# A change to a kernel

A Trainium2 kernel in raw Bass. Each change is traced through the code before it is run; then its result is given, and at the end why.

## The inputs

From the reference program:

~~~python
D_MODEL = 1024
BATCH = 1
SEQ = 256
DEPTH = 2
GRID_W = 64
CTX_LEN = 256
HEAD_DIM = 64
N_HEADS_TOTAL = D_MODEL // HEAD_DIM
A_HEADS = N_HEADS_TOTAL // 2
A_KV_HEADS = A_HEADS // 4
A_REP = A_HEADS // A_KV_HEADS
B_HEADS = N_HEADS_TOTAL // 4
C_HEADS = N_HEADS_TOTAL // 4
DIFF_DIM = HEAD_DIM // 2
WIN_H_MAX = 8
WIN_W = 16
Q_BLOCK = 128
FFN_DIM = ((8 * D_MODEL // 3 + 127) // 128) * 128
ROPE_THETA = 10000.0
EPS = 1e-6
IN_SIZES = (A_HEADS * HEAD_DIM, A_KV_HEADS * HEAD_DIM, A_KV_HEADS * HEAD_DIM,
            B_HEADS * HEAD_DIM, B_HEADS * HEAD_DIM, B_HEADS * HEAD_DIM,
            C_HEADS * HEAD_DIM, C_HEADS * HEAD_DIM, C_HEADS * HEAD_DIM)
IN_COLS = A_HEADS * HEAD_DIM + 2 * A_KV_HEADS * HEAD_DIM + 3 * B_HEADS * HEAD_DIM + 3 * C_HEADS * HEAD_DIM
N_META = 16
BLOCK = 128
N_PAD = BLOCK - N_META
FOX_HEADS = 8
FOX_HEAD_DIM = D_MODEL // 16
FOX_WIDTH = FOX_HEADS * FOX_HEAD_DIM
GLA_HEADS = 4
GLA_WIDTH = D_MODEL // 2
GLA_DK = GLA_DV // 2
def setup_inputs(seed=0):
    out = dict(first_inputs(seed))
    for name, value in second_inputs(seed + 1).items():
        if name != "x":
            out[name + "_2"] = value
    return out
def setup_inputs(seed=0):
    import zlib
    import numpy as np
    out = dict(_drawn_inputs(seed))
    spreads = {}
    factors = {'g_norm1': 8.0,
     'gq_a': 8.0,
     'gk_a': 8.0,
     'gq_b': 8.0,
     'gk_b': 8.0,
     'rpb_b': 8.0,
     'gq_c': 8.0,
     'gk_c': 8.0,
     'lambda_q1': 6.446,
     'lambda_k1': 5.477,
     'lambda_q2': 5.983,
     'lambda_k2': 3.208,
     'g_subln': 22.815,
     'g_norm2': 5.505,
     'conv_b': 5.971,
     'g_gla_out_2': 95.966,
     'g_post_ffn1_2': 24.032,
     'g_pre_ffn2_2': 22.549,
     'g_post_ffn2_2': 45.577,
     'w_alpha_up_2': 4.149,
     'b_alpha_2': 8.0,
     'b_f_2': 64.0,
     'g_pre_ffn1_2': 8.0,
     'g_pre_mix_2': 8.0,
     'g_post_mix_2': 26.657}
    for name, (base, spread) in spreads.items():
        noise = np.random.default_rng([zlib.crc32(name.encode()), seed]).standard_normal(out[name].shape)
        drawn = base * np.exp(spread * noise) if base else spread * noise
        out[name] = __import__('jax').numpy.asarray(drawn.astype(out[name].dtype))
    for name, factor in factors.items():
        out[name] = (out[name] * factor).astype(out[name].dtype)
    return out
~~~

## The kernel

This version passes the check below. Parts that the changes do not touch are left out, as marked.

~~~python
import math
from contextlib import ExitStack
import numpy as np
import concourse.bass as bass
from concourse import mybir
F32 = mybir.dt.float32
F32R = mybir.dt.float32r
I32 = mybir.dt.int32
ALU = mybir.AluOpType
ACT = mybir.ActivationFunctionType
AX = mybir.AxisListType
P = 128
D = 1024
KT = D // P
FT = 22
TX = 256
TC = 256
T1 = TX + TC
NMETA = 16
T2 = NMETA + TX
EPS = 1e-6
NEG = -1e30
RING = 4
CH = KT * P
ADA_RING = 4
AHEAD = 3
GROUP = 3
X0 = T1 - TX
X2 = X0 - NMETA
BANK = 512
# ... lines 31 to 36 stand in the diff
MIX_DENSE, MIX = 41, 49
FIRST_GV, FIRST_FV, FIRST_FQK, FIRST_GR, FIRST_GATE = 5, 9, 13, 21, 25
Z_AT, DIAG_AT, EDGE_AT, LEV_AT, FOX_AT, GLA_AT, SILU_AT = 4, 6, 9, 10, 16, 18, 31
FOX_PER, FOX_END = (3, 2), (12, 20)
_ROWS1 = (("b_ada", 48), ("g_norm1", 8), ("g_norm2", 8), ("conv_w", 132), ("conv_b", 44), ("gq_a", 1), ("gk_a", 1),
          ("gq_b", 1), ("gk_b", 1), ("gq_c", 1), ("gk_c", 1), ("g_subln", 1), ("lambda_q1", 1), ("lambda_k1", 1),
          ("lambda_q2", 1), ("lambda_k2", 1))
# ... lines 44 to 47 left out
    for rows in (_ROWS1, _ROWS2):
        for layer in range(2):
            for name, count in rows:
                at[name, layer] = n
                n += count
    return at, -(-n // P) * P
def mix_order():
# ... lines 55 to 60 stand in the diff
    def over(self, base, d):
        return self.i * (self.unroll // d) + (base + self.k) // d
def steps(eng, n, unroll, peel=0):
    turns = n // unroll
    if turns - peel < 2:
        peel = turns
    for i in range(peel):
        for k in range(unroll):
            yield Step(i, k, unroll)
    if turns > peel:
        with eng.Fori(peel, turns) as i:
            for k in range(unroll):
                yield Step(i, k, unroll)
    for k in range(n - turns * unroll):
        yield Step(turns, k, unroll)
class Stage:
    def __init__(self, name, source, n, tiles, n0, g0):
        self.name, self.source, self.n, self.tiles, self.n0, self.g0 = name, source, n, tiles, n0, g0
# ... lines 79 to 102 left out
def build_program(nc, io):
    stages, n_chunks = plan()
    row, n_rows = vector_rows()
    ctx = ExitStack()
    with ctx:
# ... lines 108 to 117 left out
        base = nc.sbuf_base - slab_bytes if nc.sbuf_base >= slab_bytes else 0
        xT = sb("xT", [P, KT, T1])
        hH = sb("hH", [P, KT, T1], F32R)
        hL = sb("hL", [P, KT, T1], F32R)
# ... lines 122 to 126 left out
        cols = sb("cols", [P, n_rows])
        eps_col = sb("eps_col", [P, 1])
        mod = sb("mod", [P, NADA, 2])
        amod = sb("amod", [P, 2, KT, 2])
# ... lines 131 to 149 left out
        nh32 = sb("nh32", [P, KT, T1])
        top[0] = ffn_top + 4 * 2 * T1
        nsq = sb("nsq", [P, 2, T1])
        nrstd = sb("nrstd", [P, 2, T1])
# ... lines 154 to 169 left out
        ada_raw = nc.alloc_sbuf_tensor_at("ada_raw", [P, ADA_RING, CH], F32, offset=base + top[0])
# ... lines 171 to 179 left out
        ada_rows = sb("ada_rows", [P, 4 * P])
        silu_first = sb("silu_first", [P, KT, 32])
# ... lines 182 to 236 left out
        sp = sb("sp", [P, 3, 2, T2])
# ... lines 238 to 244 left out
        ps = ctx.enter_context(nc.psum_tensor("ps", [P, 8, BANK], F32))
# ... lines 246 to 248 left out
        ada_loaded = [sem(f"ada_loaded{s}") for s in range(ADA_RING)]
# ... lines 250 to 252 left out
        ada_row_ready = sem("ada_row_ready")
        ada_turned = sem("ada_turned")
# ... lines 255 to 276 left out
        mod_ready = sem("mod_ready")
# ... lines 278 to 281 left out
        root_ready = sem("root_ready")
# ... lines 283 to 285 left out
        t_ready = sem("t_ready")
        hh_ready = sem("hh_ready")
        h_ready = sem("h_ready")
# ... lines 289 to 382 left out
        norms = {}
# ... lines 384 to 388 left out
        before = None
# ... lines 390 to 399 left out
        split_before, post_before = {}, {}
# ... lines 401 to 407 left out
        def segments(n):
            if n.T == T1:
                return ((0, TX, 0, X0, X0), (TX, TC, 1, 0, 0))
            return ((0, TX, 0, X0, 0),)
        def xs(k, lo):
            return xT[:, k, X2 + lo:T1]
        class PairStep:
            def __init__(self, l, n, idx, qt, m, ends):
# ... lines 416 to 423 left out
                for c in range(2):
                    r0, n = 64 * c, 64
# ... lines 426 to 433 left out
                    else:
                        keys, tile = [h[:, 5 + p, :] for h in (qkH, qkL)], p
                        self.v.append(384 + 64 * (2 * (p - 6) + c))
                        r0, n = r0 + 32 * m, 32
# ... lines 438 to 475 left out
        def head_chunk(l, i):
            st, j = (S[f"k{l}"], i) if i < 5 else (S[f"q{l}"], i - 5)
            return st, Step(0, j, 8), (st.g0 + j) % 4, head_tiles(l)[i]
        SUMS = {3: (0, 1), 4: (2, 3), **{c: (c - 1,) for c in range(5, 14)}}
        TURNS = {4: (0,), 5: (1, 2, 3), **{c: (c - 2,) for c in range(6, 15)}}
        def ada_hook(h):
            return ADA_FIRST + 2 * h, ADA_FIRST + 2 * h + 1
        def roped_by(l, i):
            return N_ROPE * l + ropes_before[i] + 1
        S = stages
# ... lines 486 to 492 left out
            return bank_free[g % 4], g // 4 + 2
        ADA_GROUPS = NADA // 4
        block = ctx.enter_context(nc.Block())
        @block.sync
        def _(sp):
            sp.dma_start(rows_in[:], io["rows"].rearrange("(g p) c -> p g c", p=P)).then_inc(rows_loaded, 16)
# ... lines 499 to 509 stand in the diff
                down = st.name.startswith("down")
                for s in steps(sp, st.n, 12 if down else RING):
                    if st.n0 == 0 and s.j < EARLY:
                        continue
                    slot = (st.n0 + s.k) % RING
                    sp.wait_ge(l_split, st.n0 + s.j + 1)
                    if down:
                        part = s.k % 3
                        size = DOWN_PARTS[part] * P
                        src = w[bass.ds(s.over(0, 3), 1), :, part * CH:part * CH + size].rearrange("o p c -> (o p) c")
                    else:
                        size = CH
                        src = w[bass.ds(s.j + first, 1)].rearrange("o p c -> (o p) c")
                    sp.dma_start(raw[:, slot, 0:size], src).then_inc(raw_loaded[slot], 16)
            out = io["out"].rearrange("(k p) t -> p k t", p=P)
            for q in range(4):
                sp.wait_ge(last_pair, q + 1)
                sp.dma_start(out[:, 2 * q:2 * q + 2], xT[:, 2 * q:2 * q + 2, X0:T1]).then_inc(out_done, 16)
            sp.wait_ge(out_done, 64)
        @block.gpsimd
        def _(pool):
            pool.dma_start(ident[:], io["ident"]).then_inc(tables_loaded, 16)
            pool.dma_start(xT[:, :, X0:T1], io["xT"].rearrange("(k p) t -> p k t", p=P)).then_inc(x_loaded, 16)
            pool.dma_start(xT[:, :, 0:TC], io["ctxT"].rearrange("(k p) t -> p k t", p=P)).then_inc(x_loaded, 16)
            for l in range(2):
                def attention_tables():
                    pool.dma_start(band[:], io["band"]).then_inc(attn_tables, 16)
                    for qt in range(2):
                        for r in range(2):
                            first = 3 - (2 * qt + r)
                            pool.dma_start(bias_b[64 * r:64 * r + 64, qt].rearrange("p h (k c) -> p h k c", c=64),
                                           io["rpb"][l, :, :, first:first + 4, :]).then_inc(attn_tables, 16)
                if l == 0:
                    pool.wait_ge(ada_used, ADA_FIRST)
                else:
                    pool.wait_ge(h_ready, 8 * (2 * l + 1))
                pool.dma_start(blocks[:], io["blocks"]).then_inc(head_tables, 16)
                pool.dma_start(rope[:], io["rope"]).then_inc(head_tables, 16)
                if l == 0:
                    for j in range(ADA_FIRST, NADA):
                        pool.wait_ge(ada_used, j - 3 if j < ADA_FIRST + 2 else j - 1)
                        pool.dma_start(ada_raw[:, j % 2, :], io["w_ada"][0, j]).then_inc(ada_rest_loaded[j % 2], 16)
# ... lines 552 to 555 left out
                for st in pair_steps(l):
                    pool.wait_ge(pair_inv, st.g + 1)
                    for c in range(2):
                        w = probs[:, st.g % 4, c, 0:st.nk]
                        last = pool.tensor_scalar(w, w, hinv[:, st.g % 4, c:c + 1], lam[:, l, 6:7] if st.m else 1.0, ALU.mult,
                                                  ALU.mult)
                    last.then_inc(pair_scaled, 1)
                if l == 0:
                    for j in range(NADA):
                        pool.wait_ge(ada_used, NADA + j)
                        pool.dma_start(ada_next[:], io["w_ada"][1, j]).then_inc(ada_next_loaded, 16)
            pool.wait_ge(h_ready, 24)
            pool.dma_start(xT[:, :, X2:X0], io["metaT"].rearrange("(k p) t -> p k t", p=P)).then_inc(meta_loaded, 16)
            for l in range(2):
                pool.wait_ge(y_ready, y_tiles[f"down1_{l}"] + 8)
                for dst, name in ((mask[:, T2 - P:T2], "causal"), (lmask[:], "lmask"), (wal[32:48], "wal%d" % l)):
                    src = io["w_alpha"][l].rearrange("r (t c) -> r t c", c=P) if name.startswith("wal") else io[name]
                    pool.dma_start(dst, src).then_inc(mix_tables, 16)
        @block.tensor
        def _(pe):
            def product(out, a_h, a_l, b_h, b_l, start, stop):
                pe.matmul(out, a_h, b_h, start=start, stop=False)
                pe.matmul(out, a_h, b_l, start=False, stop=False)
# ... lines 579 to 590 stand in the diff
                        pe.matmul(ps[:, bank, lo:T], w_h, src[0][:, k, lo:T], start=k == 0, stop=False)
                        pe.matmul(ps[:, bank, lo:T], w_l, src[0][:, k, lo:T], start=False, stop=False)
                    pe.wait_ge(low, base + k + 1)
                    for slot, bank in tiles:
                        last = pe.matmul(ps[:, bank, lo:T], tile_w(slot, k)[0], src[1][:, k, lo:T], start=False, stop=k == KT - 1)
                        if k == KT - 1:
                            last.then_inc(chunk_used, 1)
            def feature_major(st, T, src=(hH, hL), peel=0, after=None, skip=0, mid=None, lo=0):
                for s in steps(pe, st.n, RING, peel=max(peel, skip > 0)):
                    if isinstance(s.j, int) and s.j < skip:
                        continue
                    slot, bank = (st.n0 + s.k) % RING, (st.g0 + s.k) % 4
                    pe.wait_ge(l_split, RING + st.n0 + s.j + 1)
                    pe.wait_ge(bank_free[bank], s.over(st.g0, 4) + 1)
                    for k in range(KT):
                        last = product(ps[:, bank, lo:T], *tile_w(slot, k), src[0][:, k, lo:T], src[1][:, k, lo:T],
# ... lines 607 to 612 left out
            def token_major(st, tiles, hook):
                for i, (j, w) in enumerate(groups(st)):
                    slot, banks = (st.n0 + j) % RING, [(st.g0 + j + i) % 4 for i in range(w)]
# ... lines 616 to 626 left out
            def ada_chunk(bank, t, chunk, pad):
                for k in range(KT):
                    j = 32 * (k % 4)
                    last = pe.matmul(ps[j:j + 32, bank, t * P:(t + 1) * P], pad[:, k, :], chunk[:, k * P:(k + 1) * P],
                                     start=k < 4, stop=k >= 4)
                last.then_inc(ada_used, 1)
            def turn_rows(bank, g, rows):
                for t in range(4):
                    last = pe.matmul(ps[:, bank, bass.ds(g * 8 + 2 * t, 2)], rows[:, t * P:(t + 1) * P], ada_sel[:],
                                     start=True, stop=True)
                last.then_inc(ada_turned, 1)
            def next_ada_first(s):
                if s.j >= 4 + GROUP:
                    return
                if s.j == 4:
                    pe.wait_ge(ada_row_ready, ADA_GROUPS + 1)
# ... lines 643 to 646 left out
            def next_ada(s):
                g = s.i + 1
                if s.k == 0:
                    pe.wait_ge(ada_row_ready, ADA_GROUPS + g)
# ... lines 651 to 654 left out
            def down(st, T, src, p0, lo=0):
                for s in steps(pe, st.n, 12):
                    slot, bank, part = (st.n0 + s.k) % RING, (st.g0 + s.k // 3) % 4, s.k % 3
# ... lines 658 to 667 left out
            def norm(n):
                pe.wait_ge(sq_added, (KT - 2) * (n.idx + 1))
                pe.matmul(ps[:, 5, 0:n.T], ones[:], n.nrstd[:, 0, 0:n.T], start=True, stop=False)
                pe.wait_ge(sq_ready, 8 * n.idx + 8)
                pe.matmul(ps[:, 5, 0:n.T], ones[:], n.nsq[:, 1, 0:n.T], start=False, stop=True).then_inc(ss_ready, 1)
# ... lines 673 to 677 left out
            def pair_attention(l):
# ... lines 679 to 699 left out
                def values(st):
                    pe.wait_ge(even_copied, st.g + 1)
                    pe.wait_ge(odd_copied, st.g + 1)
                    if l == 0 and st.g == 0:
                        pe.wait_ge(mod_ready, 2)
# ... lines 705 to 729 left out
            pe.sem_inc(chunk_used, RING)
# ... lines 731 to 740 left out
            for l in range(2):
                tq = T1 if l == 0 else TX
                n = norms["n1", l]
                if l == 1:
                    norm(n)
                else:
                    pe.wait_ge(silu_c_ready, 1)
                    for j in range(ADA_FIRST):
                        g, slot = j // 4, j % ADA_RING
# ... lines 750 to 763 stand in the diff
                    g = (ADA_FIRST + 2 * h) // 4
                    if h % 2 == 0:
                        pe.wait_ge(ada_row_ready, g)
                        if h:
                            turn_rows(7, g - 1, ada_rows)
                    for j in ada_hook(h):
                        pe.wait_ge(ada_rest_loaded[j % 2], 16 * (h + 1))
                        ada_chunk(6, j % 4, ada_raw[:, j % 2, :], silu_first)
                tiles = head_tiles(l)
                def head_sums(i):
                    _, _, size, _, T = tiles[i]
# ... lines 775 to 786 left out
                    pe.matmul(ps[:, 5, 0:TX], blocks[:, 2, :], qk[:, tiles[i][0], 0:TX], start=True, stop=True).then_inc(rot_ready, 1)
                def in_values(i, t):
                    if i == 0 and t == 3:
                        head_sums(N_HEADT - 1)
                        rest_ada(11)
                        rotated(N_HEADT - 2)
                    if i and t % 2:
# ... lines 794 to 800 stand in the diff
                    slot = (st.n0 + s.j) % RING
                    pe.wait_ge(l_split, RING + st.n0 + s.j + 1)
                    pe.wait_ge(bank_free[bank], (st.g0 + s.j) // 4 + 1)
                    for k in range(KT):
                        last = product(ps[:, bank, 0:T], *tile_w(slot, k), hH[:, k, 0:T], hL[:, k, 0:T], k == 0, k == KT - 1)
                    last.then_inc(chunk_used, 1)
                    head_sums(SUMS[i][0])
# ... lines 808 to 813 left out
                if l == 0:
                    pe.wait_ge(ada_row_ready, ADA_GROUPS)
                    turn_rows(7, ADA_GROUPS - 1, ada_rows)
# ... lines 817 to 832 left out
                if l == 0:
                    pe.wait_ge(ada_row_ready, 2 * ADA_GROUPS)
                    turn_rows(7, ADA_GROUPS - 1, ada_next_rows)
            def mix(l):
                st, n = S[f"mix_{l}"], norms["pre_mix", l]
                def dense(ci):
                    kind, di = ORDER[ci]
                    slot = (st.n0 + ci) % RING
# ... lines 841 to 855 left out
                def out_tiles(kind, j, slot):
                    high, low = (foxHL[:, 0:4], foxHL[:, 4:8]) if kind == "fox" else (glaH[:], glaL[:])
# ... lines 858 to 930 left out
                def cross():
                    pe.wait_ge(xlev_ready, 8 * l + 1)
                    pe.wait_ge(lev_read, 8 * l + 1)
                    for h in range(4):
                        p0, t = (h % 2) * 64, h // 2
                        k0 = edge[p0:p0 + 64, 0, t, 0:NMETA]
# ... lines 937 to 1025 left out
        def _(act):
            links = [0]
            def link(ins):
                links[0] += 1
                ins.then_inc(act_chain, 1)
                act.wait_ge(act_chain, links[0])
            def split(st, s, ahead=AHEAD):
                base = st.n0 + ahead
                if isinstance(s.j, int) and base + s.j >= n_chunks:
                    return
                slot = (base + s.k) % RING
                act.wait_ge(raw_loaded[slot], s.over(base, RING) * 16 + 16)
                act.wait_ge(chunk_used, base + s.j + 1)
                act.activation(wh[:, slot, :], raw[:, slot, :], ACT.Copy).then_inc(h_split, 1)
# ... lines 1040 to 1045 left out
            def modulated(n):
                base = 8 * split_before[n.idx]
                for k in range(KT):
                    act.wait_ge(t_ready, base + k + 1)
                    for t0, tn, c, _, _ in segments(n):
                        ins = act.activation(hH[:, k, t0:t0 + tn], n.nh32[:, k, t0:t0 + tn], ACT.Identity,
                                             bias=mod[:, (24 if n.which else 0) + k, c:c + 1])
# ... lines 1053 to 1070 left out
            def pair_attention(l):
# ... lines 1072 to 1079 left out
                def exps(st):
# ... lines 1081 to 1083 left out
                    for c in range(2):
                        last = act.activation(probs[:, st.g % 4, c, 0:st.nk], ps[:, 2 * (st.g % 2) + c, 0:st.nk], ACT.Exp,
                                              bias=hmax[:, st.g % 2, c:c + 1], accum_out=hsum[:, st.g % 4, c:c + 1])
# ... lines 1087 to 1121 left out
            def silus(st, p0, lo):
# ... lines 1123 to 1126 left out
                for s in steps(act, st.n, RING, peel=1):
# ... lines 1128 to 1130 left out
                    pair = s.over(0, 2)
# ... lines 1132 to 1137 left out
            def values_to_sbuf(st, dst, tiles, after):
                for which, (j, w) in enumerate(groups(st)):
# ... lines 1140 to 1142 left out
                    for i in range(w):
                        bank, t0, tn = (st.g0 + j + i) % 4, i * 2, min(4 // w, tiles - i * 2)
# ... lines 1145 to 1148 left out
            def mix(l):
# ... lines 1150 to 1159 left out
                for ci in range(MIX):
# ... lines 1161 to 1199 left out
                    if 0 <= h < 4 and odd:
# ... lines 1201 to 1203 left out
                        act.activation(grs[:, lo:], ps[:, 7, lo:T2], ACT.Ln, bias=eps_col[:]).then_inc(gla_ln, 1)
                        act.wait_ge(gla_ln, 4 * l + h + 1)
                        act.activation(grs[:, lo:], grs[:, lo:], ACT.Exp, scale=-0.5).then_inc(gla_rs, 1)
                    if ci == Z_AT + 1:
# ... lines 1208 to 1210 left out
                        for t in range(2):
                            ins = act.activation(z2[:, 0, t, :], ps[:, 6 + t, 0:T2], ACT.Identity, bias=col("b_alpha_2", l, t))
                        link(ins)
                        ins = act.activation(z5[0:8, 1, :], z5[0:8, 0, :], ACT.Abs)
                        link(act.activation(z2[:, 1], z2[:, 0], ACT.Abs))
                        act.sem_inc(z_in, 1)
# ... lines 1217 to 1219 left out
                        act.activation(z2[:, 1], z2[:, 2], ACT.Ln, bias=1.0).then_inc(z_ln, 1)
# ... lines 1221 to 1264 left out
            link(act.activation(silu_c[:], cols[:, 0:16].rearrange("p (s k) -> p k s", s=2), ACT.Silu))
            act.activation(silu_first[:, :, 0:2], silu_c[:], ACT.Copy).then_inc(silu_c_ready, 1)
            for l in range(2):
                n = norms["n1", l]
                if l == 0:
                    act.preload_act_table_set("natural_log_exp_and_others")
                    act.wait_ge(lam_sum, 1)
                    act.activation(lam[:, :, 2:4], ps[:, 6, 0:4].rearrange("p (l c) -> p l c", c=2), ACT.Exp).then_inc(lam_exp, 1)
# ... lines 1273 to 1283 stand in the diff
                    g, T = N_HEADT * l + i, tiles[i][4]
                    act.wait_ge(head_ss, g + 1)
                    if i >= 2:
                        act.wait_ge(head_n, g - 1)
                    act.activation(hln[:, i % 2, 0:T], ps[:, 4, 0:T], ACT.Ln, bias=eps_col[:]).then_inc(head_ln, 1)
                    act.wait_ge(head_ln, g + 1)
                    act.activation(hrs[:, i % 2, 0:T], hln[:, i % 2, 0:T], ACT.Exp, scale=-0.5).then_inc(head_rs, 1)
                def head_high(i):
                    t, turned, T = tiles[i][0], tiles[i][3], tiles[i][4]
                    act.wait_ge(head_n, N_HEADT * l + i + 1)
                    if turned is not None:
# ... lines 1295 to 1302 left out
                for i in range(N_HEADT):
                    st, s, bank, (t, _, _, _, T) = head_chunk(l, i)
# ... lines 1305 to 1343 left out
                for s in steps(act, st.n, RING, peel=1):
                    bank, r, part = (st.g0 + s.k) % 4, (s.k // 2) % 2, s.k % 2
                    pair = s.over(0, 2)
                    split(st, s)
                    wait_tile(st, s)
                    if part == 0 and not (isinstance(pair, int) and pair < 2):
                        act.wait_ge(act32_ready, p0 + pair - 1)
                    tap, b = row["conv_w", l] + 44 + FT * part, row["conv_b", l] + FT * part
                    act.activation(conv[:, r, part, 0:tq], ps[:, bank, 0:tq], ACT.Identity,
                                   bias=cols[:, bass.ds(pair + b, 1)],
                                   scale=cols[:, bass.ds(pair + tap, 1)]).then_inc(conv_mid, 1)
                    if part == 1:
                        if not (isinstance(pair, int) and pair == 0):
                            round_act(s.k // 2 + 1, pair - 1)
                        act.wait_ge(conv_done, p0 + pair + 1)
# ... lines 1359 to 1376 left out
            for l in range(2):
                def ffn(which):
# ... lines 1379 to 1383 left out
                    for s in steps(act, st.n, 12, peel=2 * (st.n0 + st.n == n_chunks)):
                        split(st, s)
                        if s.k % 3 == 2:
# ... lines 1387 to 1391 left out
                            act.activation(y2[:, tile, lo:].rearrange("p a t -> p (a t)"), ps[:, bank, lo:T2], ACT.Copy,
                                           scale=gains2[:, l, 2 * which - 2, tile]).then_inc(bank_free[bank], 1)
                    act.drain()
                    act.sem_inc(y_ready, 8)
# ... lines 1396 to 1412 left out
                act.sem_inc(y_ready, 8)
# ... lines 1414 to 1420 left out
        def _(dve):
            links = [0]
            def link(ins):
                links[0] += 1
                ins.then_inc(dve_chain, 1)
                dve.wait_ge(dve_chain, links[0])
            def split(st, s, ahead=AHEAD):
                base = st.n0 + ahead
                if isinstance(s.j, int) and base + s.j >= n_chunks:
                    return
                slot = (base + s.k) % RING
                dve.wait_ge(h_split, base + s.j + 1)
                dve.tensor_tensor(wl[:, slot, :], raw[:, slot, :], wh[:, slot, :].bitcast(F32),
                                  ALU.subtract).then_inc(l_split, 1)
# ... lines 1435 to 1440 left out
            def add_square(n):
# ... lines 1442 to 1447 left out
                ins = dve.tensor_tensor(n.nrstd[:, 0, n.lo:T], n.nsq[:, 0, n.lo:T] if k == 1 else n.nrstd[:, 0, n.lo:T],
                                        n.nsq[:, k % 2 if ring else k, n.lo:T], ALU.add)
                if ring:
                    ins.then_inc(sq_added, 1)
                elif k == KT - 2:
                    ins.then_inc(sum_ready, 1)
                else:
                    link(ins)
            def transition(p, n=None, st=None):
                g0 = 8 * post_before[p.idx]
                dve.wait_ge(root_ready, p.idx + 1)
                def scaled(k):
                    dve.tensor_tensor(p.nh32[:, k, p.lo:], y2[:, k, p.lo:], p.rstd, ALU.mult).then_inc(post_t, 1)
                def added(k):
                    dve.wait_ge(post_t, g0 + k + 1)
                    dve.tensor_tensor(xs(k, p.lo), p.nh32[:, k, p.lo:], xs(k, p.lo), ALU.add).then_inc(x_tile, 1)
# ... lines 1464 to 1473 left out
                dve.sem_inc(x_ready, 1)
                if n:
                    rest(n, KT - 1)
                    split(st, Step(0, 0, RING))
                    for _ in range(KT - 2):
                        add_square(n)
                    split(st, Step(0, 1, RING))
                    dve.wait_ge(root_ready, n.idx + 1)
            def last_norm(p):
                dve.wait_ge(root_ready, p.idx + 1)
                rstd = p.rstd.unsqueeze(1).to_broadcast([P, 2, TX])
                def scaled(q):
                    t = slice(2 * q, 2 * q + 2)
                    dve.tensor_tensor(p.nh32[:, t, p.lo:], y2[:, t, p.lo:], rstd, ALU.mult).then_inc(last_scaled, 1)
                scaled(0)
                for q in range(4):
                    if q < 3:
                        scaled(q + 1)
                    t = slice(2 * q, 2 * q + 2)
                    dve.wait_ge(last_scaled, q + 1)
                    dve.tensor_tensor(xT[:, t, X0:T1], p.nh32[:, t, p.lo:], xT[:, t, X0:T1], ALU.add).then_inc(last_pair, 1)
            def rest(n, k):
# ... lines 1496 to 1522 stand in the diff
                    split(st, s)
                    if per == 3 and s.k % 3 != 2:
                        continue
                    t = s.over(0, 3) if per == 3 else s.j
                    bank = (st.g0 + (s.k // 3 if per == 3 else s.k)) % 4
                    wait_tile(st, s)
                    segs = ((0, TX, 0, X0), (TX, TC, 1, 0)) if T == T1 else ((0, TX, 0, X0),)
                    for t0, tn, c, x0 in segs:
                        x = xT[:, bass.ds(t, 1), x0:x0 + tn].rearrange("p a t -> p (a t)")
                        g = mod[:, bass.ds(t + gate, 1), c:c + 1].rearrange("p a c -> p (a c)")
                        last = dve.scalar_tensor_tensor(x, ps[:, bank, t0:t0 + tn], g, x, ALU.mult, ALU.add)
# ... lines 1534 to 1536 left out
                dve.sem_inc(x_ready, 8)
            def next_ada_rows(g):
                dve.wait_ge(ada_used, g * 4 + (NADA + 4))
                dve.wait_ge(ada_turned, g + ADA_GROUPS)
                dve.tensor_copy(ada_next_rows[:], ps[:, 4, :]).then_inc(ada_row_ready, 1)
            def pair_attention(l):
# ... lines 1543 to 1546 left out
                for i in range(n + 7):
                    if 9 <= i and i - 9 < n and run[i - 9].last and run[i - 9].diff:
                        st = run[i - 9]
                        dve.wait_ge(diff_h, 2 * l + st.idx + 1)
                        dve.tensor_tensor(hL[:, st.p, 0:tq], csum[:, 0:tq], hH[:, st.p, 0:tq].bitcast(F32),
                                          ALU.subtract).then_inc(diff_l, 1)
# ... lines 1553 to 1568 left out
                    if 5 <= i < n + 5 and run[i - 5].last and not run[i - 5].diff:
                        st = run[i - 5]
                        dve.wait_ge(pair_h, 6 * l + st.idx - 1)
                        dve.tensor_tensor(hL[:, st.p, 0:tq], ps[:, st.bank, 0:tq], hH[:, st.p, 0:tq].bitcast(F32),
                                          ALU.subtract).then_inc(pair_l, 1)
                    if 8 <= i and i - 8 < n and run[i - 8].last and run[i - 8].diff:
                        st = run[i - 8]
                        dve.wait_ge(diff_rs, 2 * l + st.idx + 1)
                        dve.scalar_tensor_tensor(csum[:, 0:tq], csum[:, 0:tq], qgain[:, l, 6:7], crs, ALU.mult,
                                                 ALU.mult).then_inc(diff_n, 1)
            def mix(l):
# ... lines 1580 to 1612 left out
                def decayed(lev):
# ... lines 1614 to 1617 left out
                    for c0, n in spans(lev):
                        dlo, dup = halves(dec[:, 0], c0, n, b)
                        xlo, xup = halves(xlev[:, lev % 2], c0, n, b)
                        klo, _ = halves(k, c0, n, b)
                        _, qup = halves(q, c0, n, b)
# ... lines 1623 to 1638 left out
                def edges():
# ... lines 1640 to 1644 left out
                    dve.tensor_tensor(dec[:, 1, :, 0:P], ends[1].to_broadcast([P, 2, P]), cb[:, :, 144:272],
                                      ALU.add).then_inc(dec_in, 1)
# ... lines 1647 to 1683 left out
                def evict(pos):
# ... lines 1685 to 1691 left out
                    src, scale = ps[:, bank, lo:T2], 1.0
# ... lines 1693 to 1708 left out
                    dve.scalar_tensor_tensor(dst, src, scale, rstd_mix[:, lo:], ALU.mult, ALU.mult).then_inc(mix_evicted, 1)
                for ci in range(MIX):
# ... lines 1711 to 1728 left out
                    if 0 <= h < 4 and rest == 0:
                        dve.wait_ge(gla_rs, 4 * l + h + 1)
                        dve.scalar_tensor_tensor(gsb[:, h, late:], osb[:, h % 2, late:], col("g_gla_out_2", l, h), grs[:, late:], ALU.mult,
                                                 ALU.mult).then_inc(gla_n, 1)
# ... lines 1733 to 1768 left out
                    if 0 <= p < 4 and rest == 0:
                        dve.wait_ge(fox_h, 4 * l + p + 1)
                        dve.tensor_tensor(foxHL[:, 4 + p, late:], ps[:, 6, late:T2], foxHL[:, p, late:].bitcast(F32),
                                          ALU.subtract).then_inc(fox_l, 1)
                    if ci == SILU_AT + 1:
                        dve.wait_ge(gr_silu, l + 1)
                        dve.tensor_tensor(gsb[:, :, late:], gsb[:, :, late:], gr[:, :, late:], ALU.mult).then_inc(gla_m, 1)
                    if ci == SILU_AT + 3:
                        dve.wait_ge(gla_h, l + 1)
                        dve.tensor_tensor(glaL[:, :, late:], gsb[:, :, late:], glaH[:, :, late:].bitcast(F32), ALU.subtract).then_inc(gla_l, 1)
# ... lines 1779 to 1788 left out
            dve.sem_inc(consts_set, 1)
            dve.sem_inc(l_split, RING)
            for b in range(4):
                dve.sem_inc(bank_free[b], 1)
# ... lines 1793 to 1799 left out
            dve.sem_inc(cols_ready, 1)
# ... lines 1801 to 1811 left out
            for l in range(2):
                dve.tensor_scalar(lam[:, l, 6:7], lam[:, l, 4:5], 0.6 * math.exp(-0.3 * l) - 0.8, None, ALU.add)
            for l in range(2):
                def modulation(t0, t1, groups):
                    dve.wait_ge(ada_turned, ADA_GROUPS * l + groups)
                    products = ps[:, 7, 2 * t0:2 * t1].rearrange("p (t c) -> p t c", c=2)
                    r = row["b_ada", l]
                    link(dve.tensor_tensor(mod[:, t0:t1], products,
                                           cols[:, r + t0:r + t1].unsqueeze(2).to_broadcast([P, t1 - t0, 2]), ALU.add))
                    for w, name in ((0, "g_norm1"), (1, "g_norm2")):
                        if t0 <= 24 * w + 8 < t1:
                            r = row[name, l]
                            last = dve.scalar_tensor_tensor(amod[:, w], mod[:, 24 * w + 8:24 * w + 16, :], 1.0,
                                                            cols[:, r:r + KT].unsqueeze(2).to_broadcast([P, KT, 2]), ALU.add,
                                                            ALU.mult)
                    link(last)
                    dve.sem_inc(mod_ready, 1)
                def ada_rows_of(g, bank):
                    dve.wait_ge(ada_used, 4 * g + 4)
                    if g:
                        dve.wait_ge(ada_turned, g)
                    dve.tensor_copy(ada_rows[:], ps[:, bank, :]).then_inc(ada_row_ready, 1)
# ... lines 1834 to 1854 stand in the diff
                    dve.wait_ge(head_rs, N_HEADT * l + i + 1)
                    dve.scalar_tensor_tensor(qk[:, t, 0:T], qk[:, t, 0:T], qgain[:, l, gcol:gcol + 1], hrs[:, i % 2, 0:T],
                                             ALU.mult, ALU.mult).then_inc(head_n, 1)
                def head_roped(i):
                    t, which = tiles[i][0], tiles[i][3]
                    if which is None:
                        return
                    b = ropes_before[i] % 2
                    dve.wait_ge(rot_ready, roped_by(l, i))
                    dve.tensor_tensor(rtmp[:, b, 0], qk[:, t, 0:TX], rope[:, 2 * which], ALU.mult)
                    link(dve.tensor_tensor(rtmp[:, b, 1], ps[:, 5, 0:TX], rope[:, 2 * which + 1], ALU.mult))
                    dve.tensor_tensor(qk[:, t, 0:TX], rtmp[:, b, 0], rtmp[:, b, 1], ALU.add).then_inc(roped, 1)
                def head_low(i):
                    t, T = tiles[i][0], tiles[i][4]
                    dve.wait_ge(qk_high, N_HEADT * l + i + 1)
                    dve.tensor_tensor(qkL[:, t, 0:T], qk[:, t, 0:T], qkH[:, t, 0:T].bitcast(F32), ALU.subtract).then_inc(qk_low, 1)
                for i in range(N_HEADT):
                    st, s, _, _ = head_chunk(l, i)
# ... lines 1873 to 1923 left out
                def rest_act(back, j):
                    dve.wait_ge(actH_ready, p0 + j + 1)
                    one = (slice(None), bass.ds(j, 1), slice(0, tq))
                    dve.tensor_tensor(actL[one].rearrange("p a t -> p (a t)"), act32[:, back % 2, 0:tq],
                                      actH[one].rearrange("p a t -> p (a t)").bitcast(F32), ALU.subtract).then_inc(actL_ready, 1)
                for s in steps(dve, st.n, RING, peel=1):
                    bank, r, part = (st.g0 + s.k) % 4, (s.k // 2) % 2, s.k % 2
                    pair = s.over(0, 2)
# ... lines 1932 to 1939 left out
                    dve.scalar_tensor_tensor(y[:, :, 1:TX], v[:, :, 0:TX - 1], cols[:, bass.ds(pair + w0, 1)],
                                             y[:, :, 1:TX], ALU.mult, ALU.add).then_inc(conv_tap, 1)
                    dve.wait_ge(conv_tap, g + 1)
                    ins = dve.scalar_tensor_tensor(y[:, :, 0:TX - 1], v[:, :, 1:TX], cols[:, bass.ds(pair + w0 + 88, 1)],
                                                   y[:, :, 0:TX - 1], ALU.mult, ALU.add)
                    ins.then_inc(bank_free[bank], 1)
                    if part == 1:
                        dve.drain()
                        dve.sem_inc(conv_done, 1)
                        if not (isinstance(pair, int) and pair == 0):
                            rest_act(s.k // 2 + 1, pair - 1)
                        dve.wait_ge(silu_ready, p0 + pair + 1)
                        dve.tensor_tensor(act32[:, r, 0:tq], conv[:, r, 0, 0:tq], conv[:, r, 1, 0:tq],
                                          ALU.mult).then_inc(act32_ready, 1)
# ... lines 1954 to 1965 left out
            dve.wait_ge(root_ready, norms["pre_ffn1", 0].idx + 1)
            for l in range(2):
                def ffn(which):
# ... lines 1969 to 1971 left out
                    def rest_act(back, j):
                        dve.wait_ge(actH_ready, p0 + j + 1)
                        one = (slice(None), bass.ds(j, 1), slice(lo, T2))
                        dve.tensor_tensor(actL2[one].rearrange("p a t -> p (a t)"), act32b[:, back % 2, lo:],
                                          actH2[one].rearrange("p a t -> p (a t)").bitcast(F32),
                                          ALU.subtract).then_inc(actL_ready, 1)
                    for s in steps(dve, st.n, RING, peel=1):
                        if not presplit(st, s, st):
                            split(st, s)
                        pair = s.over(0, 2)
                        bank, r = (st.g0 + s.k) % 4, (s.k // 2) % 2
                        wait_tile(st, s)
                        if s.k % 2 == 0:
                            dve.tensor_tensor(silu2[:, r, lo:], ps[:, bank, lo:T2], rstd,
                                              ALU.mult).then_inc(bank_free[bank], 1)
                            continue
                        if not (isinstance(pair, int) and pair < 2):
                            dve.wait_ge(actL_ready, p0 + pair - 1)
# ... lines 1990 to 2077 left out
    both = lambda w: np.stack([packed(w[l]) for l in range(2)])
# ... lines 2079 to 2094 left out
    for which in (1, 2):
# ... lines 2096 to 2098 left out
def kernel(**inputs):
# ... lines 2100 to 2103 left out
    arrays, io = {}, {}
    for name, a in {**laid_out(given), **constant_tables()}.items():
        a = np.ascontiguousarray(a)
        arrays[f"in_{name}"] = a
        io[name] = nc.dram_tensor(f"in_{name}", a.shape, mybir.dt.from_np(a.dtype), kind="ExternalInput").ap()
    io["out"] = nc.dram_tensor("out_x", (D, TX), F32, kind="ExternalOutput").ap()
# ... lines 2110 to 2112 left out
~~~

## The check

Each version is built for the chip and then run in the instruction-level simulator with its race detector on. The run must end, and the outputs must be finite and agree with the reference within bounds. A version can fail by a data race, a semaphore race, a deadlock, NaN or inf, wrong values, a read of memory that it has not written, or a refusal by the build. The simulator fills memory that was never written with NaN and refuses most reads of bytes that still belong to an earlier tile.

## Change 1, to the kernel above

~~~diff
--- before.py
+++ after.py
@@ -31,6 +31,7 @@
 NADA = 6 * KT
 ADA_FIRST = 2 * KT
 EARLY = 3
+RAW_AT = 6
 DOWN_PARTS = (8, 8, 6)
 TILES2 = ((0, 16), (16, 128), (144, 128))
 GLA_LEVELS = 7
@@ -55,6 +56,8 @@
     tail = [("fox", 0), ("dense", 33), ("fox", 1), ("dense", 34), ("fox", 2), ("dense", 35), ("fox", 3), ("dense", 36),
             ("gla", 0), ("dense", 37), ("gla", 1), ("dense", 38), ("dense", 39), ("gla", 2), ("dense", 40), ("gla", 3)]
     return [("dense", i) for i in range(33)] + tail
+def first_chunk(j):
+    return KT * (j % 2) + j // 2
 class Step:
     def __init__(self, i, k, unroll):
         self.i, self.k, self.unroll, self.j = i, k, unroll, i * unroll + k
@@ -499,11 +502,11 @@
             for j in range(ADA_FIRST):
                 if j >= ADA_RING:
                     sp.wait_ge(ada_used, j - ADA_RING + 1)
-                if j == ADA_FIRST - 4:
+                if j == RAW_AT:
                     for c in range(EARLY):
                         sp.wait_ge(l_split, c + 1)
                         sp.dma_start(raw[:, c, :], io["w_qk"][0, KT + c]).then_inc(raw_loaded[c], 16)
-                sp.dma_start(ada_raw[:, j % ADA_RING, :], io["w_ada"][0, j]).then_inc(ada_loaded[j % ADA_RING], 16)
+                sp.dma_start(ada_raw[:, j % ADA_RING, :], io["w_ada"][0, first_chunk(j)]).then_inc(ada_loaded[j % ADA_RING], 16)
             for st in stages.values():
                 w = io[st.source[0]][st.source[1]]
                 first = st.source[2] if len(st.source) > 2 else 0
@@ -579,12 +582,12 @@
                 return pe.matmul(out, a_l, b_h, start=False, stop=stop)
             def tile_w(slot, t):
                 return wh[:, slot, t * P:(t + 1) * P], wl[:, slot, t * P:(t + 1) * P]
-            def first_group(st, high, low, base, src=(hH, hL), lo=0, T=T2):
+            def first_group(st, high, low, base, src=(hH, hL), lo=0, T=T2, ks=range(KT)):
                 tiles = [((st.n0 + c) % RING, (st.g0 + c) % 4) for c in range(GROUP)]
                 for c, (slot, bank) in enumerate(tiles):
                     pe.wait_ge(l_split, RING + st.n0 + c + 1)
                     pe.wait_ge(bank_free[bank], (st.g0 + c) // 4 + 1)
-                for k in range(KT):
+                for k in ks:
                     pe.wait_ge(high, base + k + 1)
                     for slot, bank in tiles:
                         w_h, w_l = tile_w(slot, k)
@@ -750,14 +753,18 @@
                         if j % 4 == 0 and g >= 2:
                             pe.wait_ge(ada_row_ready, g - 1)
                         pe.wait_ge(ada_loaded[slot], 16 * (j // ADA_RING + 1))
-                        ada_chunk(g % 2, j % 4, ada_raw[:, slot, :], silu_first)
-                        if j == ADA_FIRST - 5:
+                        ada_chunk(3 + g % 2, j % 4, ada_raw[:, slot, :], silu_first)
+                        if j == 2 * 4:
                             norm(n)
                         if j % 4 == 3 and g >= 1:
                             pe.wait_ge(ada_row_ready, g)
-                            turn_rows(7, g - 1, ada_rows)
+                            turn_rows(7 - (g - 1) % 2, g - 1, ada_rows)
+                        if j == 3 * 4 - 1:
+                            first_group(S["k0"], hh_ready, h_ready, 0, T=T1, ks=range(0, 2))
+                    first_group(S["k0"], hh_ready, h_ready, 0, T=T1, ks=range(2, 4))
                     pe.wait_ge(ada_row_ready, ADA_FIRST // 4)
-                    turn_rows(7, ADA_FIRST // 4 - 1, ada_rows)
+                    turn_rows(6, ADA_FIRST // 4 - 1, ada_rows)
+                    first_group(S["k0"], hh_ready, h_ready, 0, T=T1, ks=range(4, KT))
                 def rest_ada(h):
                     if l == 1:
                         return
@@ -794,7 +801,8 @@
                         rest_ada(10 + 2 * i + t // 2)
                         if i == 1 and t == 1:
                             rotated(N_HEADT - 1)
-                first_group(S[f"k{l}"], hh_ready, h_ready, 8 * split_before[n.idx], T=T1)
+                if l == 1:
+                    first_group(S["k1"], hh_ready, h_ready, 8 * split_before[n.idx], T=T1)
                 rest_ada(0)
                 for i in range(GROUP, N_HEADT):
                     st, s, bank, (_, _, _, _, T) = head_chunk(l, i)
@@ -1273,11 +1281,12 @@
                     act.wait_ge(x_loaded, 32)
                     for k in range(KT):
                         square(n, k)
+                    for c in range(AHEAD - 1):
+                        split(Stage("", None, 0, 0, 0, 0), Step(0, c, RING), 0)
                 root(n)
                 tq = T1 if l == 0 else TX
                 if l == 0:
-                    for c in range(AHEAD):
-                        split(Stage("", None, 0, 0, 0, 0), Step(0, c, RING), 0)
+                    split(Stage("", None, 0, 0, 0, 0), Step(0, AHEAD - 1, RING), 0)
                 modulated(n)
                 tiles = head_tiles(l)
                 def head_root(i):
@@ -1496,27 +1505,30 @@
                 dve.wait_ge(hh_ready, 8 * split_before[n.idx] + k + 1)
                 dve.scalar_tensor_tensor(hL[:, k, n.lo:T2], xs(k, n.lo), col(n.which, n.layer, k), hH[:, k, n.lo:T2].bitcast(F32), ALU.mult,
                                          ALU.subtract).then_inc(h_ready, 1)
+            def scaled(n, k):
+                for t0, tn, c, x0, r0 in segments(n):
+                    ins = dve.scalar_tensor_tensor(n.nh32[:, k, t0:t0 + tn], xT[:, k, x0:x0 + tn],
+                                                   amod[:, n.which, k, c:c + 1], n.nrstd[:, 1, r0:r0 + tn], ALU.mult,
+                                                   ALU.mult)
+                ins.then_inc(t_ready, 1)
+            def shifted(n, k):
+                base = 8 * split_before[n.idx]
+                dve.wait_ge(t_ready, base + k + 1)
+                dve.wait_ge(hh_ready, base + k + 1)
+                for t0, tn, c, _, _ in segments(n):
+                    ins = dve.scalar_tensor_tensor(hL[:, k, t0:t0 + tn], n.nh32[:, k, t0:t0 + tn],
+                                                   mod[:, (24 if n.which else 0) + k, c:c + 1],
+                                                   hH[:, k, t0:t0 + tn].bitcast(F32), ALU.add, ALU.subtract)
+                ins.then_inc(h_ready, 1)
             def norm(n, before_scale=None):
                 if before_scale:
                     before_scale()
                 dve.wait_ge(root_ready, n.idx + 1)
-                base = 8 * split_before[n.idx]
                 for k in range(KT + 1):
                     if k < KT:
-                        for t0, tn, c, x0, r0 in segments(n):
-                            ins = dve.scalar_tensor_tensor(n.nh32[:, k, t0:t0 + tn], xT[:, k, x0:x0 + tn],
-                                                           amod[:, n.which, k, c:c + 1], n.nrstd[:, 1, r0:r0 + tn], ALU.mult,
-                                                           ALU.mult)
-                        ins.then_inc(t_ready, 1)
+                        scaled(n, k)
                     if k >= 1:
-                        j = k - 1
-                        dve.wait_ge(t_ready, base + j + 1)
-                        dve.wait_ge(hh_ready, base + j + 1)
-                        for t0, tn, c, _, _ in segments(n):
-                            ins = dve.scalar_tensor_tensor(hL[:, j, t0:t0 + tn], n.nh32[:, j, t0:t0 + tn],
-                                                           mod[:, (24 if n.which else 0) + j, c:c + 1],
-                                                           hH[:, j, t0:t0 + tn].bitcast(F32), ALU.add, ALU.subtract)
-                        ins.then_inc(h_ready, 1)
+                        shifted(n, k - 1)
             def add_gated(st, l, gate, T, unroll, then):
                 per = unroll // 4 if unroll == 12 else 1
                 for s in steps(dve, st.n, unroll, peel=2):
@@ -1834,21 +1846,41 @@
                 def rest_rows(h):
                     if l == 0 and h % 2:
                         ada_rows_of((ADA_FIRST + 2 * h) // 4, 6)
-                def first_modulation():
-                    modulation(0, ADA_FIRST if l == 0 else NADA, ADA_FIRST // 4 if l == 0 else ADA_GROUPS)
+                def first_modulation(g):
+                    dve.wait_ge(ada_turned, g + 1)
+                    pair, r, gain = slice(2 * g, 2 * g + 2), row["b_ada", 0], row["g_norm1", 0] + 2 * g
+                    shift_scale = mod[:, 0:2 * KT].rearrange("p (v k) c -> p k v c", v=2)[:, pair]
+                    bias = cols[:, r:r + 2 * KT].rearrange("p (v k) -> p k v", v=2)[:, pair]
+                    for i in range(2):
+                        turned = ps[:, 7 - g % 2, 8 * g + 4 * i:8 * g + 4 * i + 4].rearrange("p (v c) -> p v c", c=2)
+                        last = dve.tensor_tensor(shift_scale[:, i], turned, bias[:, i].unsqueeze(2).to_broadcast([P, 2, 2]), ALU.add)
+                    link(last)
+                    link(dve.scalar_tensor_tensor(amod[:, 0, pair], mod[:, KT + 2 * g:KT + 2 * g + 2, :], 1.0,
+                                                  cols[:, gain:gain + 2].unsqueeze(2).to_broadcast([P, 2, 2]), ALU.add, ALU.mult))
                 if l == 0:
                     n = norms["n1", 0]
                     dve.wait_ge(tables_loaded, 16)
                     link(dve.tensor_reduce(ada_sel[:], ident[:].rearrange("p (j c) -> p c j", c=32)[:, 0:2, :], AX.X, ALU.add))
-                    ada_rows_of(0, 0)
+                    ada_rows_of(0, 3)
                     for _ in range(KT - 2):
                         add_square(n)
-                    ada_rows_of(1, 1)
-                    ada_rows_of(2, 0)
-                    for c in range(AHEAD):
+                    ada_rows_of(1, 4)
+                    for c in range(AHEAD - 1):
                         split(Stage("", None, 0, 0, 0, 0), Step(0, c, RING), 0)
-                    ada_rows_of(3, 1)
-                norm(norms["n1", l], before_scale=first_modulation)
+                    dve.wait_ge(root_ready, 1)
+                    for g in range(ADA_FIRST // 4):
+                        first_modulation(g)
+                        scaled(n, 2 * g)
+                        scaled(n, 2 * g + 1)
+                        if g == 0:
+                            split(Stage("", None, 0, 0, 0, 0), Step(0, AHEAD - 1, RING), 0)
+                        shifted(n, 2 * g)
+                        shifted(n, 2 * g + 1)
+                        if g < 2:
+                            ada_rows_of(g + 2, 3 + g % 2)
+                    dve.sem_inc(mod_ready, 1)
+                else:
+                    norm(norms["n1", 1], before_scale=lambda: modulation(0, NADA, ADA_GROUPS))
                 tiles = head_tiles(l)
                 def head_scaled(i):
                     t, gcol, _, _, T = tiles[i]
~~~

### Trace

1. Hunks in diff order.
 - `RAW_AT = 6` is a constant. `first_chunk(j)` is a DRAM index permutation.
 - sync: the `raw` loads move from j=12 to j=6; `w_ada[0, first_chunk(j)]` replaces `w_ada[0, j]`.
 - PE: `first_group` gains `ks`. Ada chunks move from banks 0/1 to 3/4, turned rows alternate between banks 7 and 6, `norm(n)` runs at j=8 instead of 11, and `first_group` for k0 splits into ks 0-1, 2-3, 4-7. The later call runs only for l=1.
 - ACT: splits 0 and 1 precede `root`; split 2 follows it.
 - DVE: `scaled` and `shifted` are factored out. `first_modulation(g)` writes `mod` and `amod` by pairs. Row copies and splits are interleaved, and one `mod_ready` increment comes at the end.

2. Does the permutation agree with the reader? `ADA_FIRST`=16, `KT`=8. For j=4g+2i+v, `first_chunk` gives 8v+2g+i. So group 0 holds 0,8,1,9 and group 3 holds 6,14,7,15. `turn_rows` puts t at column 8g+2t. The read `8 * g + 4 * i` with `(v c)` therefore takes shift 2g+i (v=0), then scale 2g+i (v=1). The output `mod[:, 0:2 * KT]` viewed as `p k v c`, sliced by `pair` and indexed i, is [P,2,2] at chunks 2g+i and 8+2g+i. The bias takes the same two columns. `amod[:, 0, pair]` reads `mod[:, KT + 2 * g...]`, with gain columns 2g and 2g+1. All match. Layer 1 and the rest of layer 0 still load in natural order, and `modulation` serves them.

3. Are the new operands legal? `tensor_tensor` has one PSUM input (`turned`) and one SBUF input, with a 3-D [P,2,2] fp32 output in SBUF. The Trainium skill's PSUM page allows one PSUM tensor input per VectorE instruction. No matmul writes more than one bank.

4. Banks 3/4 for ada chunks. `first_group` uses `(st.g0 + c) % 4`; k0 is the first stage (the base literal 0 and `st.n0 == 0` with `EARLY` fit), so banks 0,1,2. Group g=0 writes bank 3, g=1 bank 4, g=2 bank 3, g=3 bank 4. Before j=8 PE waits `ada_row_ready` ≥ 1, the copy of bank 3; before j=12 it waits ≥ 2, the copy of bank 4. DVE calls `ada_rows_of(0, 3)`, `(1, 4)`, then `3 + g % 2` for groups 2 and 3, giving 3 and 4. They match. Head chunk 3 in bank 3 and head sums in bank 4 come after `pe.wait_ge(ada_row_ready, ADA_FIRST // 4)`, so both last copies are complete.

5. Do the partial sums of `first_group` survive the interleaving? `first_mm` clears bits only in the bank it writes, per the Trainium skill's PSUM page. Between the slices PE writes banks 3, 4, 6 and 7 only. `start=k == 0` falls in the first slice alone; `stop` and `chunk_used` fall at k=7, in the third. The accumulation is intact, and no eviction can begin before `chunk_used`.

6. Banks 7 and 6 for turned rows. PE calls: j=7 turns group 0 into `7 - 0`=7; j=11 group 1 into 6; j=15 group 2 into 7; the last call puts group 3 into 6. DVE reads `7 - g % 2`: 7, 6, 7, 6. Can PE write bank 7 for group 2 while DVE reads group 0? PE waits `ada_row_ready` ≥ 3, incremented by `ada_rows_of(2, 3)`, issued after `first_modulation(0)` and its links. Group 3 into bank 6 waits ≥ 4, from `ada_rows_of(3, 4)`, after `first_modulation(1)`. Both are ordered.

7. Bank 6 has two other users near these turns. ACT reads `ps[:, 6, 0:4]` for `lam`. The first new write to bank 6 is at j=11, after `norm(n)` at j=8 waited `sq_ready` ≥ 8, which the squares issued after that Exp complete; ACT is strict FIFO. That is ordered. Then `rest_ada(0)` writes bank 6 with `ada_chunk(6, ...)`. Does the DVE read for group 3 precede it? The third `first_group` slice waits `h_ready` ≥ 8, set by `shifted(n, 7)`, after `first_modulation(3)` and its links. Ordered. Bank 7 is next written at columns 32 onward in `rest_ada(2)`, later still.

8. Deadlock walk.
 - sync at j=6 has waited `ada_used` ≥ 3, then `l_split` ≥ 1..3, met by `dve.sem_inc(l_split, RING)`. The loads do not need the ACT splits.
 - ACT squares, splits 0 and 1 (`raw_loaded` 16; `chunk_used` is already 4), then reaches `root`.
 - DVE: `ada_rows_of(0, 3)` at `ada_used` 4, six `add_square`, `ada_rows_of(1, 4)` at `ada_used` 8 and `ada_turned` 1 (PE j=7), splits 0 and 1, `root_ready`.
 - PE at j=8 runs `norm`, needing six adds and eight squares; none needs PE past j=3. At j=11 it waits `ada_row_ready` 2 and turns group 1.
 - First slice: `l_split` up to 7. The third split on DVE needs ACT's split after `root`, which needs only `norm`. DVE reaches it after `scaled` 0 and 1, which need `ada_turned` 1. Then `hh_ready` 1,2 come from ACT after `t_ready`, and `h_ready` 1,2 from `shifted`. No cycle.
 - DVE then copies group 2 at `ada_used` 12 and `ada_turned` 2, both issued before the slice.

9. The remaining slices. At j=12 PE needs `ada_row_ready` 2; `ada_loaded` comes from a sync wait of `ada_used` ≥ 9. At j=15 it needs ready ≥ 3 and turns group 2. Slice 2-3 needs `h_ready` 4, which needs `first_modulation(1)` on `ada_turned` 2. DVE then copies group 3 at `ada_used` 16 and `ada_turned` 3. PE waits 4 and turns group 3. DVE groups 2 and 3 need `ada_turned` 3 and 4; slice 4-7 follows. `ada_rows` is overwritten only after the matching `ada_turned`. The chain ends.

10. `mod` and ACT. ACT waits `t_ready` ≥ k+1 before taking `mod` column k as bias. The pair is written and followed by `link(last)`, then `amod` by a link, then `scaled`. The i=0 write has no link of its own, but its successor on the same queue does, and the VectorE page says a held drain separates the two; is that certain? Corrected: that page does not promise visibility from the drain alone. The semaphore wait on the later instruction, after an earlier one in a strict FIFO, closes it. Later pairs write other columns.

11. `mod_ready` now comes after `shifted(n, 7)`. Could ACT need it sooner? `modulated` as printed waits only `t_ready`; the printed l=0 path has no `mod_ready` wait, and PE's printed wait is 2, much later. `root` is left out, but it precedes `modulated` for every norm and needs only `ss_ready` in kind.

12. Earlier writes and aliasing. `raw`, `wh` and `hH` are now written while `ada_raw` is still live. Their addresses are partly left out. `hH` and `hL` are separate `sb` tensors; `blocks` and `rope` still wait `ada_used` ≥ 16; `ada_raw` slots 0/1 are refilled under unchanged waits. `raw` from j=6 follows `ada_used` 3, after the initial PE work on `rows_in`. Nothing printed shows a clash.

13. Names: `scaled` inside `transition` and `last_norm` is a local definition and hides the new one only there. For l=1, `norm` gets `modulation(0, NADA, ADA_GROUPS)`, as before.

14. Weighing: no fault found. The riskiest access is the alternating reuse of banks 6 and 7, closed by `ada_rows_of(g + 2, 3 + g % 2)` issued after `first_modulation(g)`. The remaining doubt is unseen SBUF layout. The forecast is a pass.

Verdict before the run: it passes the check (chance of passing: 85 in 100).

### Result

The version passed the check. It also gave the right result on a Trainium2 chip.

## Why change 1 passed

A near version failed with a data race:

~~~text
PsumBankConflict: PSUM bank conflict (core 0): DVE READ(ps) and the earlier PE WRITE(ps) both use PSUM bank 7, partitions 0-31, and nothing orders them: the earlier instruction is PE instruction #110 and engine DVE is only synchronized with PE instructions through #85.
Prior Instruction I-2149 :  PE Matmult wait:S[ada_row_ready]>=2 out=[dt.float32@ps_set+3592:[[4096, 128], [1, 2]]] in=[dt.float32@ada_sel_63_set:[[2, 128], [1, 2]], dt.float32@ada_rows_96_set:[[512, 128], [1, 128]]] start_tensor_calc=True stop_tensor_calc=True tile_size=(128, 128) tile_position=(0, 0) 
[cut]
~~~

From that version to this one:

~~~diff
--- before.py
+++ after.py
@@ -759,10 +759,10 @@
                         if j % 4 == 3 and g >= 1:
                             pe.wait_ge(ada_row_ready, g)
-                            turn_rows(7, g - 1, ada_rows)
+                            turn_rows(7 - (g - 1) % 2, g - 1, ada_rows)
                         if j == 3 * 4 - 1:
                             first_group(S["k0"], hh_ready, h_ready, 0, T=T1, ks=range(0, 2))
                     first_group(S["k0"], hh_ready, h_ready, 0, T=T1, ks=range(2, 4))
                     pe.wait_ge(ada_row_ready, ADA_FIRST // 4)
-                    turn_rows(7, ADA_FIRST // 4 - 1, ada_rows)
+                    turn_rows(6, ADA_FIRST // 4 - 1, ada_rows)
                     first_group(S["k0"], hh_ready, h_ready, 0, T=T1, ks=range(4, KT))
                 def rest_ada(h):
@@ -1853,5 +1853,5 @@
                     bias = cols[:, r:r + 2 * KT].rearrange("p (v k) -> p k v", v=2)[:, pair]
                     for i in range(2):
-                        turned = ps[:, 7, 8 * g + 4 * i:8 * g + 4 * i + 4].rearrange("p (v c) -> p v c", c=2)
+                        turned = ps[:, 7 - g % 2, 8 * g + 4 * i:8 * g + 4 * i + 4].rearrange("p (v c) -> p v c", c=2)
                         last = dve.tensor_tensor(shift_scale[:, i], turned, bias[:, i].unsqueeze(2).to_broadcast([P, 2, 2]), ALU.add)
                     link(last)
~~~

The tightest spot is the reuse of the turned-row banks. At j=11 PE waits `ada_row_ready` ≥ 2 and turns group 1. That second increment comes from `ada_rows_of(1, 4)`, which DVE issues before `first_modulation(0)`, so it says nothing about DVE's reads of group 0.

In the near version both groups sat in bank 7. The message names a PE matmul waiting `S[ada_row_ready]>=2` and writing at `ps_set+3592` = 7·512 + 8, the first column of group 1. The part of the message shown does not print the DVE read, but it fits `first_modulation(0)`, which has waited for `root_ready` ≥ 1 and `ada_turned` ≥ 1 only: `root_ready` puts it after `norm(n)` at j=8, and the 24 matmuls of chunks j=9 to 11 lie between that and group 1's first turn, as #85 and #110 say. The columns differ, but the PSUM page's rule, and the message, go by bank and 32-partition quadrant.

Here `turn_rows(7 - (g - 1) % 2, ...)` puts group 1 in bank 6, and `ps[:, 7 - g % 2, ...]` reads it there. Bank 7 is next written for group 2, behind `ada_row_ready` ≥ 3, and bank 6 for group 3, behind ≥ 4. Those increments come from `ada_rows_of(g + 2, 3 + g % 2)`, issued on DVE after `first_modulation(g)`, so each reuse follows the reads of the group two earlier.

The trace in hindsight. Step 6 decided it and pairs each bank reuse with the right wait.

Step 5 is false in "Between the slices PE writes banks 3, 4, 6 and 7 only": after the first slice, at j=11, the chunks j=12 to 15 go to bank 4, group 2 to bank 7 and group 3 to bank 6; bank 3 is not written. Its conclusion stands.

Step 10 is false in "a held drain separates the two": the VectorE page says the drain does not make a same-engine read-after-write safe; the step corrects this itself.

Steps 11 and 12 rest on left-out lines (`root`, the SBUF addresses), and step 4 infers that k0 starts at bank 0. The simulator and chip runs show no failure from them.

To carry over. When a PSUM result is consumed in groups instead of all at once, check for every later PE write to the same bank whether its wait comes from an increment on the consumer's read, on a later compute instruction of that engine, or behind a wait or drain that covers the read; disjoint columns of one bank × quadrant do not help.
